# A change to a kernel

A Trainium2 kernel in Tile. Each change is traced through the code before it is run; then its result is given, and at the end why.

## The inputs

From the reference program:

~~~python
D_MODEL = 1024
BATCH = 1
SEQ = 2048
DEPTH = 1
DEC_BATCH = 8
DEC_SEQ = 4
PAST_LEN = 16384
PAGE_SIZE = 128
D_MIX = D_MODEL
GLA_HEADS = 4
GLA_DV = (D_MIX // 2) // GLA_HEADS
GLA_DK = GLA_DV // 2
GLA_KW = GLA_HEADS * GLA_DK
GLA_VW = GLA_HEADS * GLA_DV
GLA_GATE_RANK = 16
GLA_GATE_TAU = 16.0
SSD_INNER = D_MIX - GLA_VW
SSD_HEAD_DIM = 64
SSD_HEADS = SSD_INNER // SSD_HEAD_DIM
SSD_GROUPS = 2
SSD_STATE = 128
SSD_CONV = 4
SSD_CONV_CH = SSD_INNER + 2 * SSD_GROUPS * SSD_STATE
CHUNK = 64
MEM_LEN = 256
XA_HEADS = 4
XA_HEAD_DIM = D_MODEL // XA_HEADS
D_FF = -(-8 * D_MODEL // (3 * 256)) * 256
IN_SIZES = (GLA_KW, GLA_KW, GLA_VW, GLA_VW, GLA_GATE_RANK, SSD_INNER, SSD_CONV_CH, SSD_HEADS)
IN_COLS = sum(IN_SIZES)
EPS = 1e-6
kernel_name = 'hymba_gla_ssd_xmem_step'
~~~

The reference program's inputs, by name, type and shape:

~~~text
x_prompt: float32 [1, 2048, 1024]
x_sample: float32 [8, 4, 1024]
mem_prompt: float32 [1, 256, 1024]
state_gla: float32 [1, 8, 4, 64, 128]
state_ssm: float32 [1, 8, 8, 64, 128]
state_conv: float32 [1, 8, 3, 1024]
cache_mem_k: float32 [1, 8, 256, 4, 256]
cache_mem_v: float32 [1, 8, 256, 4, 256]
ln_mix_pre: float32 [1, 1024]
ln_mix_post: float32 [1, 1024]
w_in: float32 [1, 1024, 3096]
gla_gate_w2: float32 [1, 16, 256]
gla_gate_b: float32 [1, 256]
gla_norm_w: float32 [1, 128]
ssd_conv_w: float32 [1, 4, 1024]
ssd_conv_b: float32 [1, 1024]
ssd_dt_bias: float32 [1, 8]
ssd_A_log: float32 [1, 8]
ssd_D: float32 [1, 8]
ssd_norm_w: float32 [1, 512]
w_out: float32 [1, 1024, 1024]
ln_xa_pre: float32 [1, 1024]
ln_xa_post: float32 [1, 1024]
mem_norm_w: float32 [1, 1024]
w_xq: float32 [1, 1024, 1024]
w_xk: float32 [1, 1024, 1024]
w_xv: float32 [1, 1024, 1024]
w_xo: float32 [1, 1024, 1024]
ln_ffn_pre: float32 [1, 1024]
ln_ffn_post: float32 [1, 1024]
w_gate: float32 [1, 1024, 2816]
w_up: float32 [1, 1024, 2816]
w_down: float32 [1, 2816, 1024]
~~~

## The kernel

This version passes the check below. Parts that the changes do not touch are left out, as marked.

~~~python
from collections import deque
from contextlib import ExitStack
import numpy as np
import concourse.bass as bass
import concourse.tile as tile
from concourse import mybir
from concourse._compat import with_exitstack
from concourse.masks import make_identity
F32 = mybir.dt.float32
F32R = mybir.dt.float32r
I32 = mybir.dt.int32
AF = mybir.ActivationFunctionType
# ... lines 13 to 15 left out
P = 128
D = 1024
# ... lines 18 to 22 left out
FF = 2816
FT = FF // P
EPS = 1e-6
MEM = 256
AHEAD = 40
COLS = dict(gmix=KT, gxa=KT, gff=KT, gmem=KT, gate_b=2, glaw=1, convw=32, convb=8, dtb=8, alog=8, Dh=8, D=4, ssd_w=4)
def f(ap):
    return ap.bitcast(F32)
@with_exitstack
def hymba_kernel(ctx: ExitStack, tc: tile.TileContext, a: dict, o: dict, dbg: dict | None = None):
# ... lines 33 to 37 left out
    const = ctx.enter_context(tc.tile_pool(name="const", bufs=1))
    sctx = ctx.enter_context(ExitStack())
    samp = sctx.enter_context(tc.tile_pool(name="samp", bufs=1, side="right"))
    small = ctx.enter_context(tc.tile_pool(name="small", bufs=4))
    wctx = ctx.enter_context(ExitStack())
    wp = wctx.enter_context(tc.tile_pool(name="wp", bufs=2))
# ... lines 44 to 46 left out
    def mxt():
        return mx.tile([P, 512], F32, name="mx")
# ... lines 49 to 51 left out
    def step(q):
        while q:
            try:
                next(q[0])
                return
            except StopIteration:
                q.popleft()
# ... lines 59 to 61 left out
    NJ = seq // 256
# ... lines 63 to 85 left out
    last = [None]
    def wload(src, pieces=1, pool=None, raws=None):
        raw = (raws or wp).tile([P, 1024], F32, name="wraw", bufs=2)
        nc.sync.dma_start(out=raw, in_=src)
        hi, lo = ((pool or wp).tile([P, 1024], F32R, name=n, bufs=1 if pool else 3) for n in ("whi", "wlo"))
        w = 1024 // pieces
        with tc.high_priority(offset=AHEAD):
# ... lines 93 to 97 left out
    def three(ps, wh, wl, ah, al, start, stop, more=False):
        nc.tensor.matmul(ps, lhsT=wh, rhs=ah, start=start, stop=False, skip_group_check=more)
        nc.tensor.matmul(ps, lhsT=wh, rhs=al, start=False, stop=False, skip_group_check=more)
        nc.tensor.matmul(ps, lhsT=wl, rhs=ah, start=False, stop=stop, skip_group_check=more)
    def rstd_of(ss, n, width, rows=P, cols=1):
        ms = small.tile([P, 8], F32, name="ms")
        nc.vector.tensor_scalar(ms[:rows, :cols], ss, 1.0 / width, EPS, op0=ALU.mult, op1=ALU.add)
        rs = small.tile([P, 8], F32, name=n)
# ... lines 106 to 132 left out
        for j, ps in enumerate(pss):
# ... lines 134 to 148 left out
    def right_pool(name):
        return actx.enter_context(tc.tile_pool(name=name, bufs=1, side="right", reuse_waits="tile"))
# ... lines 151 to 159 left out
    def tokens(b):
# ... lines 161 to 167 left out
            sss = small.tile([P, 8], F32, name="ss")
# ... lines 169 to 177 left out
        ss = small.tile([P, 8], F32, name="ss")
# ... lines 179 to 192 left out
        rs = rstd_of(ss[:, 0:4], "rs", D, cols=4)
        if has_s:
            nc.vector.tensor_copy(rcol[:, 0:4], rs[:, 0:4])
        ps = mxt()
# ... lines 197 to 224 left out
        for kt in range(KT):
# ... lines 226 to 245 left out
    for _ in tokens(0):
# ... lines 247 to 253 left out
    ahead = const.tile([P, 8], F32, name="ahead")
# ... lines 255 to 274 left out
    wqk = tc.dram_tile([2, 4, P, 2, 512], F32, name="wqk")
    wvo = tc.dram_tile([2, 4, P, 2, 512], F32, name="wvo")
    kv = tc.dram_tile([2, 8, P, MEM], F32, name="kv")
    def memory():
      with ExitStack() as mctx:
        pm = mctx.enter_context(tc.tile_pool(name="pm", bufs=1, side="right"))
# ... lines 281 to 285 left out
        def load(q):
            r = mt_([P, 2, MEM], "memr", bufs=2)
            nc.scalar.dma_start(out=r, in_=a["memT"][q * 2 * P:(q + 1) * 2 * P].rearrange("(k p) m -> p k m", p=P))
            raws.append(r)
# ... lines 290 to 300 left out
        ss = mt_([P, 2], "mss")
# ... lines 302 to 311 left out
        rs = rstd_of(ss[:, 0:2], "rs", D, cols=2)
        ps = mxt()
# ... lines 314 to 320 left out
        for which, weights in enumerate((a["w_xk"], a["w_xv"])):
            for u in range(8):
                _, wh, wl = wload(weights[u], 2, pm if u % 2 else None, raws=pm)
# ... lines 324 to 333 left out
    wX = tc.dram_tile([3, 4, P, 4, 512], F32, name="wX")
# ... lines 335 to 351 left out
    def folds(which):
        pa2 = late["pa2"]
        def fold_qk(n, h, Kh, Kl):
            pss = [acct() for _ in range(2)]
            _, wh, wl = wload(a["w_xqT"][n, h])
# ... lines 357 to 368 left out
        def fold_vo(n, h, Vh, Vl):
            pss = [acct() for _ in range(2)]
            _, wh, wl = wload(a["w_xo"][n, h])
# ... lines 372 to 380 left out
        for h in range(4):
# ... lines 382 to 385 left out
            hi, lo = (pa2.tile([P, 2, MEM], F32R, name=n) for n in ("fh", "fl"))
# ... lines 387 to 392 left out
    def block(b):
# ... lines 394 to 403 left out
        def pieces(pss):
            if has_s:
                return [(pss[0][:, 0:272], 0, 272, False), (pss[1][:, 0:240], 272, 512, False), (pss[1][:, 240:272], 0, 32, True)]
            return [(pss[0], 0, 512, False)]
        def fm(u):
            _, wh, wl = w_first.pop() if w_first else wload(a["w_in_fm"][u])
# ... lines 410 to 418 left out
        def fm_narrow(u):
            raw = wp.tile([P, 1024], F32, name="wraw", bufs=2)
            nc.sync.dma_start(out=raw, in_=a["w_in_fm"][u])
            both = wp.tile([P, 1024], F32R, name="whi", bufs=3)
# ... lines 423 to 455 left out
        for pp, lo, hi, of_s in fm_narrow(12):
# ... lines 457 to 527 left out
        def tm(n):
            ps = [acct() for i in range(4)]
            psv = mxt() if has_s else None
            for u in range(4):
# ... lines 532 to 539 left out
                if has_s:
                    for kk in range(2):
                        kt = 2 * u + kk
                        g0 = (kt % 4) * 32
# ... lines 544 to 566 left out
        if has_s:
            side.append(s_turn(s_z, psv, pa.tile([P, 512], F32, name="xdt")[:NS]))
# ... lines 569 to 594 left out
        def ssd_first(c):
# ... lines 596 to 600 left out
            px = mxt()
# ... lines 602 to 632 left out
        def ssd_second(c, M, xdt, xw, xD, Bt):
# ... lines 634 to 651 left out
            ss = small.tile([P, 8], F32, name="ss")
            for g in range(2):
                junk = pa.tile([P, 256], F32, name="junk")
                nc.scalar.activation(junk, y[:, g * 256:(g + 1) * 256], AF.Square, accum_out=ss[:, g:g + 1])
            rs = rstd_of(ss[:, 0:2], "rs", 256, cols=2)
            for g in range(2):
                nc.vector.tensor_scalar(y[:, g * 256:(g + 1) * 256], y[:, g * 256:(g + 1) * 256], rs[:, g:g + 1], None, op0=ALU.mult)
            return y
        def chunks(first, second, tile0):
# ... lines 661 to 663 left out
            for c in range(NCH):
                if y is not None:
# ... lines 666 to 673 left out
        side.append(chunks(ssd_first, ssd_second, 4))
        step(side)
# ... lines 676 to 682 left out
        if b + 1 < NB:
            nxt.append(tokens(b + 1))
        q = pa2.tile([P, 2, BT], F32, name="q")
        k = pa2.tile([P, 2, BT], F32, name="k")
        for j in range(2):
            for pp, lo, hi, of_s in fm(8 + j):
                if of_s:
                    keep(s_q[:, j], pp, lo, hi, of_s)
                    continue
                nc.vector.scalar_tensor_tensor(q[:, j, lo:hi], pp, 0.125, dd[j][0][:, lo:hi], op0=ALU.mult, op1=ALU.mult)
# ... lines 693 to 695 left out
        for j in range(2):
            for pp, lo, hi, of_s in fm(10 + j):
                if of_s:
                    keep(s_k[:, j], pp, lo, hi, of_s)
                    continue
                nc.vector.tensor_tensor(k[:, j, lo:hi], pp, dd[j][1][:, lo:hi], op=ALU.mult)
# ... lines 702 to 717 left out
        def gla_first(c):
            cs = slice(c * CH, (c + 1) * CH)
# ... lines 720 to 734 left out
        def gla_second(c, am, kt_):
            cs = slice(c * CH, (c + 1) * CH)
# ... lines 737 to 753 left out
            for j in range(2):
                nc.vector.tensor_scalar(Sg[:, j], Sg[:, j], ebl[:, j, c:c + 1], None, op0=ALU.mult)
                nc.vector.scalar_tensor_tensor(Sg[:, j], pS[:, j * P:(j + 1) * P], el[:, j, c:c + 1], Sg[:, j], op0=ALU.mult, op1=ALU.add)
            ss = small.tile([P, 8], F32, name="ss")
            of = lambda h: po[h % 2][:, (h // 2) * P:(h // 2 + 1) * P]
            for h in range(4):
                nc.scalar.activation(v[c][:, h * P:(h + 1) * P], of(h), AF.Square, accum_out=ss[:, h:h + 1])
            rs = rstd_of(ss[:, 0:4], "rs", 128, cols=4)
            for h in range(4):
                y = gt[:, c, h * P:(h + 1) * P]
                nc.vector.scalar_tensor_tensor(y, of(h), rs[:, h:h + 1], y, op0=ALU.mult, op1=ALU.mult)
            return gt[:, c]
        side.append(chunks(gla_first, gla_second, 0))
        step(side)
    back.append(memory())
    step(back)
# ... lines 770 to 773 left out
    while side or last_folds:
        step(last_folds)
        step(side)
        step(last_folds)
# ... lines 778 to 782 left out
    hX = tc.dram_tile([seq, D], F32, name="hX")
    hXs = tc.dram_tile([NS, D], F32, name="hXs")
    sm2 = {}
    def sample_mixer():
      mixS, rsel, rmk = (sm2[n] for n in ("mixS", "rsel", "rmk"))
      with ExitStack() as mctx:
        pm = mctx.enter_context(tc.tile_pool(name="sm", bufs=1, side="right", reuse_waits="tile"))
# ... lines 790 to 797 left out
        blk = mt_([NS, NS], "blk")
        nc.vector.tensor_copy(blk.rearrange("p (r t) -> p r t", t=4), rsel.unsqueeze(2).broadcast_to([NS, NR, 4]))
        bm = mt_([NS, NS], "bm")
        nc.vector.tensor_tensor(bm, blk, triu[:NS, :NS], op=ALU.mult)
# ... lines 802 to 809 left out
        def stacked(shape, name, src, at, lo):
            t = mt_(shape, name, F32R)
            for g in at:
                nc.scalar.activation(t[32 * g:32 * g + 32], src, AF.Copy)
            nc.vector.tensor_tensor(t[32 * lo:32 * lo + 32], src, f(t)[0:32], op=ALU.subtract)
# ... lines 815 to 834 left out
        for i in range(8):
            c4 = cvs[:, i].rearrange("p (r t) -> p r t", t=4)
            nc.vector.tensor_scalar(c4, s_xbc[:, i, :, 0:4], convw[:, i, 0:1], convb[:, i:i + 1], op0=ALU.mult, op1=ALU.add)
            for j in range(1, 4):
                nc.vector.scalar_tensor_tensor(c4, s_xbc[:, i, :, j:j + 4], convw[:, i, j:j + 1], c4, op0=ALU.mult, op1=ALU.add)
        sxc = cvs
        silu(s_z, s_g, sxc)
        def sample_ssd():
# ... lines 843 to 847 left out
            nc.vector.tensor_tensor(dA, dt, ahead[:NS], op=ALU.mult)
# ... lines 849 to 853 left out
            nc.tensor.matmul(ps[0:NS, 8:16], lhsT=blk, rhs=dA, start=True, stop=True)
# ... lines 855 to 858 left out
            nc.vector.tensor_tensor(wd, ll, lc, op=ALU.subtract)
# ... lines 860 to 881 left out
            nc.vector.tensor_tensor(M, ps[0:NS, 0:256].rearrange("p (h t) -> p h t", t=NS), lc.unsqueeze(2).broadcast_to([NS, 8, NS]), op=ALU.subtract)
# ... lines 883 to 922 left out
            nc.vector.tensor_tensor(y, pyi[0:64, 0:256], y, op=ALU.add)
# ... lines 924 to 928 left out
            for g in range(2):
                for j in range(2):
                    nc.vector.scalar_tensor_tensor(yF[:, g, j], sxc[:, 2 * g + j], Dw[:, 2 * g + j:2 * g + j + 1], ps[:, j * 64 + g * NS:j * 64 + (g + 1) * NS], op0=ALU.mult, op1=ALU.add)
# ... lines 932 to 945 left out
            for r in range(NR):
# ... lines 947 to 954 left out
                nc.vector.tensor_tensor(so, so, ps, op=ALU.add)
                nc.gpsimd.dma_start(out=o["ssm_s"][r], in_=so)
                yield
        def sample_gla():
            b = mt_([P, 2, NS], "gb")
            pss = []
            for j in range(2):
                ps = mxt()
                nc.tensor.matmul(ps[:, 0:NS], lhsT=w2[:, j * P:(j + 1) * P], rhs=s_sp[0:16], start=True, stop=True)
                pss.append(ps)
            logsig(b, pss, mt_([P, 2, NS], "lsg"), NS)
            for j in range(2):
                nc.vector.tensor_tensor_scan(b[:, j], rst, b[:, j], 0.0, op0=ALU.mult, op1=ALU.add)
# ... lines 968 to 974 left out
            nc.vector.tensor_tensor(e3.rearrange("p j (r t) -> p j r t", t=4), b4[:, :, :, 3:4].broadcast_to([P, 2, NR, 4]), b4, op=ALU.subtract)
# ... lines 976 to 1002 left out
            ot = mt_([P, P], "got")
            ss = small.tile([P, 8], F32, name="ss")
            nc.scalar.activation(ot, po[:, 0:P], AF.Square, accum_out=ss[:, 0:1])
            rs = rstd_of(ss[:, 0:1], "rs", P)
            nc.vector.tensor_scalar(ot, po[:, 0:P], rs[:, 0:1], None, op0=ALU.mult)
# ... lines 1008 to 1017 left out
            for r in range(NR):
# ... lines 1019 to 1024 left out
                for h in range(4):
                    j, rows = h // 2, slice((h % 2) * 64, (h % 2) * 64 + 64)
                    nc.vector.scalar_tensor_tensor(Gr[rows, j], Gr[rows, j], ebl[rows, j, r:r + 1], ps[rows, h * P:(h + 1) * P], op0=ALU.mult, op1=ALU.add)
# ... lines 1028 to 1030 left out
        yield from sample_ssd()
        yield from sample_gla()
    def residual(parts, ss, rows, xs, of=None):
        st = small.tile([P, 8], F32, name="st", bufs=2)
        nc.vector.tensor_tensor(st[:rows, 0:1], ss[:rows, 0:1], ss[:rows, 1:2], op=ALU.add)
        rs = rstd_of(st[:rows, 0:1], "rs", D, rows=rows)
        for m, x, s in zip(parts, xs, of or parts):
            nc.vector.scalar_tensor_tensor(m[:rows], s[:rows], rs[:rows, 0:1], x[:rows], op0=ALU.mult, op1=ALU.add)
# ... lines 1039 to 1042 left out
    half = lambda t: [t[:, 0:512], t[:, 512:1024]]
    def s_proj(units, act, out, ss, gain):
        for n in range(2):
            ps = mxt()
            for u in range(4):
                w = ps_.tile([P, 1024], F32, name="sraw", bufs=2)
                nc.sync.dma_start(out=w, in_=units[n, u])
                for kk in range(2):
                    kt = 2 * u + kk
                    g0 = (kt % 4) * 32
                    nc.tensor.matmul(ps[g0:g0 + 32], lhsT=act[:, kt], rhs=w[:, kk * 512:(kk + 1) * 512], start=kt < 4, stop=kt >= 4,
                                     tile_position=(0, g0))
                yield
            sl = slice(n * 512, (n + 1) * 512)
            fold(out[:, sl], ps)
            if ss is not None:
                nc.scalar.activation(ps[:NS], out[:, sl], AF.Square, accum_out=ss[:NS, n:n + 1])
                ga = post_gain(ps_, "ga", gain, n)
                nc.vector.tensor_tensor(out[:, sl], out[:, sl], ga[:NS], op=ALU.mult)
    def s_T(src, gain, scale):
        t = ps_.tile([P, KT, NS], F32, name="sT", bufs=2)
        ps = mxt()
        for kt in range(KT):
            nc.tensor.transpose(ps[:, kt * NS:(kt + 1) * NS], src[:, kt * P:(kt + 1) * P], ident[:NS, :NS])
        pv = ps[:, 0:KT * NS].rearrange("p (k t) -> p k t", t=NS)
        if gain is not None:
            nc.vector.tensor_tensor(t, pv, gain.unsqueeze(2).broadcast_to([P, KT, NS]), op=ALU.mult)
# ... lines 1070 to 1074 left out
    def samples():
        nonlocal ps_
        yield from sample_mixer()
        with tc.tile_pool(name="ps", bufs=1, side="right", reuse_waits="tile") as ps_:
            for st in (s_mix, s_query, s_attend, s_out):
                yield from st()
    def s_mix():
        m = ps_.tile([NS, D], F32, name="s_h")
        ss = small.tile([P, 8], F32, name="s_sq", bufs=1)
        yield from s_proj(a["w_out"], sm2["mixS"], m, ss, "ln_mix_post")
        x = ps_.tile([NS, D], F32, name="s_x")
        nc.scalar.dma_start(out=x, in_=a["xs"])
        residual([m], ss, NS, [x])
        hn = ps_.tile([NS, D], F32, name="s_x")
        ss = small.tile([P, 8], F32, name="ss")
        nc.scalar.activation(hn, m, AF.Square, accum_out=ss[:NS, 0:1])
        rs = rstd_of(ss[:NS, 0:1], "rs", D, rows=NS)
        nc.vector.tensor_scalar(hn, m, rs[:NS, 0:1], None, op0=ALU.mult)
# ... lines 1093 to 1096 left out
    def s_query():
        q = ps_.tile([NS, D], F32, name="s_x")
        yield from s_proj(a["w_xq"], sv["hT"], q, None, None)
# ... lines 1100 to 1102 left out
    def s_attend():
# ... lines 1104 to 1121 left out
        nc.scalar.activation(p, psc[:, 0:MEM], AF.Exp, bias=nm[:, 0:1], accum_out=sm[:, 0:1])
# ... lines 1123 to 1125 left out
        ps = mxt()
# ... lines 1127 to 1145 left out
        ps = mxt()
# ... lines 1147 to 1152 left out
    def s_out():
        m = ps_.tile([NS, D], F32, name="s_x")
        ss = small.tile([P, 8], F32, name="s_sq", bufs=1)
        yield from s_proj(a["w_xo"], sv["oT"], m, ss, "ln_xa_post")
        residual([m], ss, NS, [sv["h"]])
# ... lines 1158 to 1166 left out
    pf, praw, pst = (ctx.enter_context(tc.tile_pool(name=n, bufs=1, reuse_waits="tile")) for n in ("pf", "praw", "pst"))
    rctx, xctx = (ctx.enter_context(ExitStack()) for _ in range(2))
    rp = rctx.enter_context(tc.tile_pool(name="rx", bufs=1, reuse_waits="tile"))
    px = xctx.enter_context(tc.tile_pool(name="px", bufs=1, side="right", reuse_waits="tile"))
    RW = 2048
    pg = pd = samp2 = s_f = None
    posts = []
    def tick():
        for g in list(posts):
            try:
                next(g)
            except StopIteration:
                posts.remove(g)
    NU = FT // 2
    xp = tc.dram_tile([7, NJ, P, 512], F32, name="xp")
# ... lines 1182 to 1184 left out
    aT = tc.dram_tile([NJ, P, NU, 512], F32, name="aT")
    wT = tc.dram_tile([4, P, NU, 512], F32, name="wT")
    yp = tc.dram_tile([NJ, P, 2048], F32, name="yp")
    BLOCKS = [list(range(j, min(j + 3, NJ))) for j in range(0, NJ, 3)]
    PARTS = [(0, 2), (2, 3), (5, 3), (8, 3)]
    AT = {"C11": 0, "C12": 1, "C21": 2, "C22": 3}
    KEEP = {"p0": "C11", "p2": "C12", "p3": "C22"}
    def stage():
        return pst.tile([P, 1024], F32, name="st", bufs=3)
    chain, seen = {}, [None]
    def pin(loose=False):
# ... lines 1196 to 1198 left out
        while k and traced[k - 1] is not seen[0]:
            k -= 1
            new.append(traced[k])
# ... lines 1202 to 1208 left out
    def sums(w, b1, b2, t):
        b = lambda t, i: t[:, i * w:(i + 1) * w]
        nc.vector.tensor_tensor(b(t, 0), b(b2, 0), b(b1, 0), op=ALU.subtract)
        nc.vector.tensor_tensor(b(t, 1), b(b2, 1), b(t, 0), op=ALU.subtract)
        yield
        nc.vector.tensor_tensor(b(b2, 0), b(b2, 1), b(b2, 0), op=ALU.subtract)
        nc.vector.tensor_tensor(b(b1, 1), b(b1, 1), b(t, 1), op=ALU.subtract)
    def pieces(w, b1, b2, t, dst):
        def put(i, t, at):
            nc.gpsimd.dma_start(out=dst(i), in_=t[:, at * w:(at + 1) * w])
        put(0, b1, 0)
        put(1, b1, 1)
        put(5, b2, 1)
        for _ in sums(w, b1, b2, t):
            put(3, t, 0)
            put(2, t, 1)
            yield
        put(4, b2, 0)
        put(6, b1, 1)
    def sample_chunk():
# ... lines 1229 to 1231 left out
        for half in range(2):
            h = pg.tile([P, D], F32, name="h", bufs=1)
            nc.sync.dma_start(out=h[:cw], in_=hXs[half * cw:(half + 1) * cw])
            yield
            yield
            ss = small.tile([P, 8], F32, name="ss")
            for n in range(2):
                junk = mxt()
                nc.scalar.activation(junk[:cw], h[:cw, n * 512:(n + 1) * 512], AF.Square, accum_out=ss[:cw, n:n + 1])
            nc.vector.tensor_tensor(ss[:cw, 2:3], ss[:cw, 0:1], ss[:cw, 1:2], op=ALU.add)
            rs = rstd_of(ss[:cw, 2:3], "rs", D, rows=cw)
            yield
            nc.vector.tensor_scalar(h[:cw], h[:cw], rs[:cw, 0:1], None, op0=ALU.mult)
# ... lines 1245 to 1249 left out
            nc.vector.tensor_tensor(t[half][:, 0:2 * w].rearrange("p (k t) -> p k t", t=cw), ps[:, 0:2 * w].rearrange("p (k t) -> p k t", t=cw),
                                    gff.unsqueeze(2).broadcast_to([P, KT, cw]), op=ALU.mult)
        yield from pieces(w, *t, lambda i: xps[i])
    def weight_sums(src, dst, u):
        b1, b2, t = (stage() for _ in range(3))
        for n, b in enumerate((b1, b2)):
# ... lines 1256 to 1258 left out
        for _ in sums(512, b1, b2, t):
# ... lines 1260 to 1263 left out
        nc.gpsimd.dma_start(out=dst[3][:, u], in_=b1[:, 512:1024])
        yield
    TURN = [0, 1, 3, 2, 5, 4, 6]
    class Unit:
        def __init__(self, src, n):
            self.w = n * P
            self.q = src(praw.tile([P, 2048], F32, name="raw", bufs=2))
            self.t, self.got = {}, {}
# ... lines 1272 to 1276 left out
        def hi(self, i):
            if i == 1:
                self.op("S1", 2, 3, ALU.add)
            if i == 3:
                self.op("S2", "S1", 0, ALU.subtract)
            if i == 2:
                self.op("S4", 1, "S2", ALU.subtract)
            if i == 5:
                self.op("S3", 0, 2, ALU.subtract)
# ... lines 1286 to 1289 left out
            hi, lo = s[:, 0:w], s[:, 512:512 + w]
            h3, l3 = (x.rearrange("p (k c) -> p k c", c=P) for x in (hi, lo))
            nc.scalar.activation(h3, v, AF.Copy)
            self.got[i] = hi, lo
            return lambda: nc.vector.tensor_tensor(l3, v, f(h3), op=ALU.subtract)
    def unit_x(src, j):
        def load(raw):
            nc.sync.dma_start(out=raw, in_=src[j])
            v = raw.rearrange("p (h u e t) -> p h u e t", h=2, e=2, t=P)
            return [v[:, i // 2, :, i % 2] for i in range(4)]
        return Unit(load, 4)
    def unit_g(u, m):
        def load(raw):
            nc.sync.dma_start(out=raw, in_=a["w_gu"][m, u].rearrange("p q c -> p (q c)"))
            return [raw[:, i * 512:(i + 1) * 512].rearrange("p (k c) -> p k c", c=P) for i in range(4)]
        return Unit(load, 4)
    def unit_d(p, j):
        u0, n = PARTS[p]
        def load(raw):
            r = raw[:, 0:n * 512]
            nc.sync.dma_start(out=r, in_=aT[j][:, u0:u0 + n].rearrange("p u c -> p (u c)"))
            v = r.rearrange("p (u e h t) -> p u e h t", e=2, h=2, t=P)
            return [v[:, :, i % 2, i // 2] for i in range(4)]
        return Unit(load, n)
# ... lines 1314 to 1342 stand in the diff
                    return
                made[0] += 1
                inside[k] = self.k, i
# ... lines 1346 to 1356 stand in the diff
        def part(i, k0, k1):
            def load(t):
                v = t[:, 0:(k1 - k0) * 512]
                nc.sync.dma_start(out=v.rearrange("p (k c) -> p k c", c=512), in_=srcs[i][:, k0:k1])
# ... lines 1361 to 1368 stand in the diff
        w = n * P + ws
        by = lambda r: r[:, 0:4 * w].rearrange("p (k w) -> p k w", w=w)
        def part(i, n0, n1):
            def load(t):
                v = t[:, 0:(n1 - n0) * 512]
                nc.sync.dma_start(out=v.rearrange("p (j c) -> p j c", c=512), in_=xp[i, js[n0]:js[n0] + n1 - n0].rearrange("j p c -> p j c"))
                return v.rearrange("p (j k c) -> p k j c", k=4, c=P), lambda r: by(r)[:, :, n0 * P:n1 * P].rearrange("p k (j c) -> p k j c", c=P)
            return load
        def sample_part(i):
            def load(t):
                v = t[:, 0:4 * ws]
                nc.sync.dma_start(out=v, in_=xps[i])
# ... lines 1381 to 1387 stand in the diff
        gain[src] = pool.tile([P, D], F32, name="ga")
        nc.sync.dma_start(out=gain[src], in_=a[src].broadcast_to([P, D]))
    def rows(j, m):
        return slice((2 * j + m) * P, (2 * j + m + 1) * P)
    def add_rows(t, src):
        nc.gpsimd.dma_start(out=t, in_=src, accum_op=ALU.add)
    def rstd_rows(ss):
        st = small.tile([P, 8], F32, name="sq3", bufs=4)
        nc.vector.tensor_tensor(st[:, 0:1], ss[:, 0:1], ss[:, 1:2], op=ALU.add)
        return rstd_of(st[:, 0:1], "rs", D)
    def scaled(y, rs, ga):
        nc.vector.scalar_tensor_tensor(y, y, rs[:, 0:1], ga, op0=ALU.mult, op1=ALU.mult)
    def pause(n):
        for _ in range(n):
            yield
    def quads(j, post, squares):
        y, ss, both = {}, {}, {}
        def ev(name, ps):
            m, n = divmod(AT[KEEP.get(name, name)], 2)
            if m not in y:
                y[m] = px.tile([P, D], F32, name="y", bufs=5)
                if squares:
                    ss[m] = small.tile([P, 8], F32, name="sq2", bufs=8)
            t = half(y[m])[n]
            if name in KEEP or name == "C21":
                nc.scalar.copy(t, ps)
            else:
                nc.vector.tensor_tensor(t, ps, t, op=ALU.add)
            if name in KEEP:
                return
            if squares:
                later.append(lambda: nc.scalar.activation(mxt(), t, AF.Square, accum_out=ss[m][:, n:n + 1]))
            if name in ("C12", "C21"):
                posts.append(post(j, m, y[m], ss.get(m), both))
        return ev
    def turned(u, by=None):
        ps = [mxt(), mxt()]
        for kt in range(KT):
            nc.tensor.transpose(ps[kt // 4][:, kt % 4 * P:(kt % 4 + 1) * P], u[:, kt * P:(kt + 1) * P], ident)
        for n in range(2):
            d = half(u)[n]
            if by is None:
# ... lines 1430 to 1432 left out
                    nc.scalar.activation(d[:, kk * P:(kk + 1) * P], ps[n][:, kk * P:(kk + 1) * P], AF.Copy, scale=by[:, kk:kk + 1])
            else:
                nc.vector.tensor_tensor(d.rearrange("p (k t) -> p k t", t=P), ps[n].rearrange("p (k t) -> p k t", t=P),
                                        by[:, 4:8].unsqueeze(2).broadcast_to([P, 4, P]), op=ALU.mult)
    def after_rows(j, m, y, ss, ga, x):
        yield
        yield
# ... lines 1440 to 1460 stand in the diff
    def after_scores(j, m, y, *_):
        yv = y.rearrange("p (h m) -> p h m", m=MEM)
        sm = small.tile([P, 8], F32, name="sm")
        nm = small.tile([P, 8], F32, name="nm")
        yield
        nc.vector.tensor_reduce(nm[:, 0:4], yv, axis=mybir.AxisListType.X, op=ALU.max, negate=True)
        for h0 in (0, 2):
            yield
            for hd in (h0, h0 + 1):
                nc.scalar.activation(yv[:, hd], yv[:, hd], AF.Exp, bias=nm[:, hd:hd + 1], accum_out=sm[:, hd:hd + 1])
        yield
        nc.vector.reciprocal(sm[:, 0:4], sm[:, 0:4])
        u = px.tile([P, D], F32, name="u", bufs=3)
        for hd in (1, 3, 0, 2):
            t = u[:, hd * MEM:(hd + 1) * MEM]
            if hd % 2:
                nc.vector.tensor_scalar(t, yv[:, hd], sm[:, hd:hd + 1], None, op0=ALU.mult)
            else:
                nc.scalar.activation(t, yv[:, hd], AF.Copy, scale=sm[:, hd:hd + 1])
        yield
        yield
        turned(u)
# ... lines 1483 to 1494 stand in the diff
            if i not in sg:
                sg[i] = pg.tile([P, 384], F32, name="sg", bufs=5)
            t = sg[i][:, 0:w]
            if name in KEEP:
                nc.scalar.copy(t, ps[:, 0:w])
            elif name == "C21":
                nc.scalar.activation(t, ps[:, 0:w], AF.Silu)
            else:
                nc.vector.tensor_tensor(t, ps[:, 0:w], t, op=ALU.add)
                later.append(lambda: nc.scalar.activation(t, t, AF.Silu))
        return ev
    def evac_up(sg, w, blk, u):
        t3 = {}
        js = BLOCKS[blk]
        n = len(js)
        og = pg.tile([P, 1536], F32, name="og")[:, 0:n * 512].rearrange("p (j q c) -> p j q c", q=4, c=P)
        by = lambda x: x[:, 0:n * P].rearrange("p (j c) -> p j c", c=P)
        def ev(name, ps):
# ... lines 1513 to 1519 left out
            if name != "C21":
                t = t3[name]
                nc.vector.tensor_tensor(t[:, 0:w], ps[:, 0:w], t[:, 0:w], op=ALU.add)
            nc.vector.tensor_tensor(og[:, :, i], by(t), by(s), op=ALU.mult)
            if w > n * P:
                nc.vector.tensor_tensor(s_f[:, 2 * u + i // 2, i % 2], t[:, n * P:w], s[:, n * P:w], op=ALU.mult)
            if name == "C21":
                nc.gpsimd.dma_start(out=aT[js[0]:js[0] + n, :, u].rearrange("j p c -> p j c"), in_=og.rearrange("p j q c -> p j (q c)"))
        return ev
    def after_down(j, m, y):
        add_rows(y, yp[j][:, m * D:(m + 1) * D])
        yield from pause(6)
        ss = small.tile([P, 8], F32, name="sq2", bufs=8)
        for n in range(2):
            nc.scalar.activation(mxt(), half(y)[n], AF.Square, accum_out=ss[:, n:n + 1])
        yield
        rs = rstd_rows(ss)
        yield
        scaled(y, rs, gain["ln_ffn_post"])
# ... lines 1539 to 1545 stand in the diff
        def ev(name, ps):
            m, n = divmod(AT[KEEP.get(name, name)], 2)
            if m not in y:
                y[m] = pd.tile([P, D], F32, name="y", bufs=7)
            t = half(y[m])[n]
            if name in KEEP or name == "C21":
                if z:
                    nc.vector.tensor_tensor(t, ps, half(z[m])[n], op=ALU.add)
                else:
                    nc.scalar.copy(t, ps)
            else:
# ... lines 1557 to 1569 stand in the diff
                    nc.gpsimd.dma_start(out=yp[j][:, m * D:(m + 1) * D], in_=y[m], **(dict(accum_op=ALU.add) if p else {}))
        return ev
    def samples_down():
        m = pd.tile([P, D], F32, name="m")[:NS]
# ... lines 1574 to 1594 stand in the diff
            yield
            nc.scalar.activation(ps[:NS], t, AF.Square, accum_out=ss[:NS, n:n + 1])
            yield
            nc.vector.tensor_tensor(t, t, half(gain["ln_ffn_post"])[n][:NS], op=ALU.mult)
            yield
        h = pd.tile([P, D], F32, name="y", bufs=7)[:NS]
        nc.sync.dma_start(out=h, in_=hXs)
        yield
        yield
        residual([m], ss, NS, [h])
        yield
        nc.sync.dma_start(out=o["ys"], in_=m[:NS])
        yield
    passes = [(kind, 0, list(range(NJ))) for kind in "osv"]
    passes += [("g", b, [(u, m) for u in range(NU) for m in range(2)]) for b in range(len(BLOCKS))]
    passes += [("d", p, list(range(NJ))) for p in range(len(PARTS))]
    RATES = {"o": (0, 9), "s": (0, 9), "v": (0, 0), "g": (5, 4), "d": (0, 8)}
    rate, due = [0, 0], [0, 0]
    aux = deque()
    flat2 = lambda w: w.rearrange("n u p k c -> n u p (k c)")
# ... lines 1615 to 1627 stand in the diff
            k, g, _ = work[n]
            kind, i, _ = passes[k]
            units[n] = unit_g(*g) if kind == "g" else unit_d(i, g) if kind == "d" else unit_x({"o": mixT, "s": xq, "v": pT}[kind], g)
    def enter(k):
        nonlocal pg, pd
        kind, i, _ = passes[k]
        rate[:] = RATES[kind]
        if kind == "o":
            gain_row(px, "ln_mix_post")
            for u in range(4):
                aux.append(weight_sums(lambda n, u=u: flat2(wqk)[n, u], wX[1], u))
        if kind == "s":
            for u in range(4):
                aux.append(weight_sums(lambda n, u=u: flat2(wvo)[n, u], wX[2], u))
        if kind == "v":
            gain_row(px, "ln_xa_post")
        if kind == "g":
            if i == 0:
                pg = fctx.enter_context(tc.tile_pool(name="pg", bufs=1, reuse_waits="tile"))
            for u in range(NU):
                if u % (len(BLOCKS) - 1) == i:
                    aux.append(weight_sums(lambda n, u=u: a["w_down"][n, u], wT, u))
        if kind == "d" and i == 0:
            fctx.close()
            pd = ctx.enter_context(tc.tile_pool(name="pd", bufs=1, reuse_waits="tile"))
            gain_row(pd, "ln_ffn_post")
            aux.append(samples_down())
            ring[:] = 8, pd
            made[0] = 7
    def leave_attention():
        nonlocal samp2, s_f
        xctx.close()
        samp2 = ctx.enter_context(tc.tile_pool(name="samp2", bufs=1, side="right", reuse_waits="tile"))
# ... lines 1661 to 1663 left out
        s_f = samp2.tile([P, FT, 2, NS // 2], F32, name="s_f")
        back.append(samples())
        back.append(sample_chunk())
    def before_loads(k):
        kind, i, _ = passes[k]
        if kind != "d":
            drain(aux)
        if kind == "g" and i + 2 == len(BLOCKS):
# ... lines 1672 to 1674 left out
    def change_rooms():
        nonlocal rp, RW
        rctx.close()
        RW = 1536
        made[0] = 0
        inside.clear()
        rp = ctx.enter_context(tc.tile_pool(name="rf", bufs=1, reuse_waits="tile"))
    order = []
    for n, (k, _, _) in enumerate(work):
        first = [(n, 0)]
        if n:
            first.insert(0 if begins[n] and k in (XG, GD) else 1, (n - 1, 6))
        order += first + [(n, i) for i in TURN[1:6]]
    order.append((len(work) - 1, 6))
    NAMES = {0: "p0", 1: "C11", 2: "p2", 3: "p3", 4: "C22", 5: "C12", 6: "C21"}
    fctx = ctx.enter_context(ExitStack())
    seen[0] = nc.cur_bb.bb.instructions[len(nc.cur_bb.bb.instructions) - 1]
    ahead_ = 4
    lo = [None]
    def part(e):
        if lo[0]:
            lo[0]()
            lo[0] = None
            n, i = order[e - 1]
            if i == 6:
                load_unit(n + 2)
# ... lines 1701 to 1722 stand in the diff
        if i == 0:
            cur = n
            if begins[n]:
                if coming:
# ... lines 1727 to 1751 stand in the diff
            banks[n, "B"] = accB.tile([P, 512], F32, name="accB")
        if i == 3:
            banks[n, "C"] = accC.tile([P, 512], F32, name="accC")
# ... lines 1755 to 1768 stand in the diff
        evs[n](NAMES[i], ps)
        todo, later[:] = list(later), []
# ... lines 1771 to 1782 stand in the diff
                due[1] -= 10
                step(aux)
        pin()
        due[0] += rate[0]
        while due[0] >= 10:
            due[0] -= 10
            step(back)
        pin(True)
        if samp2 is None and k == XG and not posts:
            leave_attention()
    while posts:
        tick()
# ... lines 1795 to 1807 left out
def layout(i):
# ... lines 1809 to 1823 left out
    return {
# ... lines 1825 to 1832 left out
        "ln_mix_post": i["ln_mix_post"], "ln_xa_post": i["ln_xa_post"], "ln_ffn_post": i["ln_ffn_post"],
        "w_in_fm": _fm(np.concatenate([wx, wq, wk, spec], axis=1)), "w_in_tm": _tm(np.concatenate([wz, wg, wv], axis=1)),
        "gla_gate_w2": i["gla_gate_w2"][0],
        "w_out": _tm(i["w_out"][0]), "w_xq": _tm(i["w_xq"][0]), "w_xqT": _tm(np.ascontiguousarray(i["w_xq"][0].T)), "w_xk": _fm(i["w_xk"][0]), "w_xv": _fm(i["w_xv"][0]),
        "w_xo": _tm(i["w_xo"][0]), "w_gu": np.stack([_quads(i["w_gate"][0]), _quads(i["w_up"][0])]), "w_down": _tm(i["w_down"][0]),
# ... lines 1838 to 1851 left out
def kernel(**inputs):
    import concourse.bacc as _bacc
    from concourse.bass_utils import run_bass_kernel_spmd as _run
# ... lines 1855 to 1858 left out
    for name, v in layout(inputs).items():
        arr = np.ascontiguousarray(v)
        arrays[f"in_{name}_dram"] = arr
        ins[name] = nc.dram_tensor(f"in_{name}_dram", arr.shape, mybir.dt.from_np(arr.dtype), kind="ExternalInput").ap()
    for name, shape in out_shapes(seq).items():
        outs[name] = nc.dram_tensor(f"out_{name}_dram", shape, F32, kind="ExternalOutput").ap()
# ... lines 1865 to 1867 left out
    got = r.results[0]
    return tuple(np.ascontiguousarray(t) for t in unlay({n: got[f"out_{n}_dram"] for n in outs}, seq))
~~~

## The check

Each version is built for the chip and then run in the instruction-level simulator with its race detector on. The run must end, and the outputs must be finite and agree with the reference within bounds. A version can fail by a data race, a semaphore race, a deadlock, NaN or inf, wrong values, a read of memory that it has not written, or a refusal by the build. The simulator fills memory that was never written with NaN and refuses most reads of bytes that still belong to an earlier tile. Tile gives a tile its slot at its first write; tiles of one tag take their slots in the order in which the code first writes them, while other ready work may be reordered; a deadlock over slots is found when the kernel is built.

## Change 1, to the kernel above

~~~diff
--- before.py
+++ after.py
@@ -1314,29 +1314,20 @@
     made, ring = [0], [7, None]
     inside, spent = {}, set()
     class Pieces:
-        def __init__(self, k, loads):
-            self.k, self.at, self.full = k, {}, set()
+        def __init__(self, k, loads, w, ahead):
+            self.k, self.w, self.at, self.full = k, w, {}, set()
             self.flat = [(i, n + 1 == len(loads[i]), ld) for i in TURN for n, ld in enumerate(loads[i])]
             self.n, self.lo, self.q = 0, None, deque()
+            for _ in range(ahead):
+                self.load()
         def load(self):
             n = self.n + len(self.q)
             if n < len(self.flat):
                 self.q.append(self.flat[n][2](stage()))
-        def smaller(self):
-            if self.lo:
-                self.lo()
-                self.lo = None
-                i, end, _ = self.flat[self.n - 1]
-                if end:
-                    self.full.add(i)
-                self.load()
-        def done(self):
-            return self.n == len(self.flat) and not self.lo
-        def step(self):
-            self.smaller()
+        def larger(self):
             if self.n == len(self.flat):
                 return
-            i, _, _ = self.flat[self.n]
+            i, end, _ = self.flat[self.n]
             if i not in self.at:
                 k = made[0] % ring[0]
                 if k in inside and inside[k] not in spent:
@@ -1346,11 +1337,27 @@
                 r = (ring[1] if k == 7 else rp).tile([P, 2 * RW], F32R, name=f"r{k}")
                 self.at[i] = r[:, 0:RW], r[:, RW:2 * RW]
             v, at = self.q.popleft()
-            hi, l = (at(r) for r in self.at[i])
+            hi, lo = (at(r) for r in self.at[i])
             nc.scalar.activation(hi, v, AF.Copy)
-            self.lo = lambda: nc.vector.tensor_tensor(l, v, f(hi), op=ALU.subtract)
             self.n += 1
-    def res_w(w, t, u0, n):
+            def smaller():
+                nc.vector.tensor_tensor(lo, v, f(hi), op=ALU.subtract)
+                if end:
+                    self.full.add(i)
+                self.load()
+            self.lo = smaller
+        def smaller(self):
+            if self.lo:
+                self.lo()
+                self.lo = None
+        def step(self):
+            self.larger()
+            self.smaller()
+        def done(self):
+            return self.n == len(self.flat)
+        def moving(self, i, k):
+            return [r[:, k * self.w:(k + 1) * self.w] for r in self.at[i]]
+    def pieces_w(k, w, t, u0, n):
         wd = lambda h, e: w[h, u0:u0 + n, :, e * 512:(e + 1) * 512].rearrange("u p c -> p u c")
         ts = lambda i: t[i][:, u0:u0 + n]
         srcs = [wd(0, 0), wd(0, 1), ts(1), ts(0), ts(2), wd(1, 1), ts(3)]
@@ -1361,8 +1368,8 @@
                 return v, lambda r: r[:, k0 * 512:k1 * 512]
             return load
         cuts = [(0, 2), (2, n)] if n > 2 else [(0, n)]
-        return [[part(i, *c) for c in cuts] for i in range(7)], 512
-    def res_g(blk):
+        return Pieces(k, [[part(i, *c) for c in cuts] for i in range(7)], 512, 3)
+    def pieces_g(k, blk):
         js = BLOCKS[blk]
         n = len(js)
         ws = NS // 2 if blk == len(BLOCKS) - 1 else 0
@@ -1381,7 +1388,7 @@
                 return v.rearrange("p (k c) -> p k c", c=ws), lambda r: by(r)[:, :, n * P:w]
             return load
         cuts = [(0, 2), (2, n)] if n > 2 else [(0, n)]
-        return [[part(i, *c) for c in cuts] + ([sample_part(i)] if ws else []) for i in range(7)], w
+        return Pieces(k, [[part(i, *c) for c in cuts] + ([sample_part(i)] if ws else []) for i in range(7)], w, 2 if k == XG else 3)
     gain = {}
     later = []
     def gain_row(pool, src):
@@ -1440,21 +1447,28 @@
         rs = rstd_rows(ss)
         yield
         scaled(y, rs, gain[ga])
-        add_rows(y, x[rows(j, m)])
-        yield from pause(4)
+        if x is None:
+            add_rows(y, hX[rows(j, m)])
+            yield from pause(4)
+        else:
+            nc.vector.tensor_tensor(y, y, x, op=ALU.add)
         nc.gpsimd.dma_start(out=hX[rows(j, m)], in_=y)
+        if x is not None:
+            yield
         s2 = small.tile([P, 8], F32, name="ss")
         for n in range(2):
             nc.scalar.activation(mxt(), half(y)[n], AF.Square, accum_out=s2[:, n:n + 1])
         yield
         rs = rstd_rows(s2)
         yield
-        u = px.tile([P, D], F32, name="u", bufs=3)
+        u = px.tile([P, D], F32, name="u", bufs=3) if x is None else x
         nc.scalar.activation(u, y, AF.Copy, scale=rs[:, 0:1])
         yield
         return u
     def after_mix(j, m, y, ss, _):
-        u = yield from after_rows(j, m, y, ss, "ln_mix_post", a["x"])
+        x = px.tile([P, D], F32, name="u", bufs=3)
+        nc.sync.dma_start(out=x, in_=a["x"][rows(j, m)])
+        u = yield from after_rows(j, m, y, ss, "ln_mix_post", x)
         turned(u)
         yield
         nc.gpsimd.dma_start(out=xq[j][:, m * D:(m + 1) * D], in_=u)
@@ -1483,12 +1497,24 @@
         yield
         nc.gpsimd.dma_start(out=pT[j][:, m * D:(m + 1) * D], in_=u)
     def after_values(j, m, y, ss, both):
-        u = yield from after_rows(j, m, y, ss, "ln_xa_post", hX)
+        u = yield from after_rows(j, m, y, ss, "ln_xa_post", None)
         turned(u, gff)
         both[m] = u
-        if m:
-            yield
-            yield from pieces(512, both[0], u, stage(), lambda i: xp[i, j])
+        yield
+        def put(i, t, at):
+            nc.gpsimd.dma_start(out=xp[i, j], in_=t[:, at * 512:(at + 1) * 512])
+        if m == 0:
+            put(1, u, 1)
+            put(0, u, 0)
+            return
+        put(5, u, 1)
+        t, b1 = stage(), both[0]
+        for _ in sums(512, b1, u, t):
+            put(3, t, 0)
+            put(2, t, 1)
+            yield
+        put(6, b1, 1)
+        put(4, u, 0)
     def evac_gate(sg, w):
         def ev(name, ps):
             i = AT[KEEP.get(name, name)]
@@ -1539,7 +1565,25 @@
         add_rows(y, hX[rows(j, m)])
         yield from pause(5)
         nc.gpsimd.dma_start(out=o["y"][rows(j, m)], in_=y)
-    def evac_d(p, j, z, h):
+    def after_direct(j, m, y, ss, h, last):
+        if not last:
+            yield
+        if last:
+            nc.scalar.activation(mxt(), half(y)[0], AF.Square, accum_out=ss[:, 0:1])
+            nc.vector.tensor_tensor(half(y)[1], half(y)[1], half(gain["ln_ffn_post"])[1], op=ALU.mult)
+            rs = rstd_rows(ss)
+            nc.vector.tensor_tensor(half(y)[0], half(y)[0], half(gain["ln_ffn_post"])[0], op=ALU.mult)
+            for n in (1, 0):
+                t = half(y)[n]
+                nc.vector.scalar_tensor_tensor(t, t, rs[:, 0:1], half(h)[n], op0=ALU.mult, op1=ALU.add)
+                nc.sync.dma_start(out=o["y"][rows(j, m), n * 512:(n + 1) * 512], in_=t)
+            return
+        rs = rstd_rows(ss)
+        yield
+        scaled(y, rs, gain["ln_ffn_post"])
+        nc.vector.tensor_tensor(y, y, h, op=ALU.add)
+        nc.sync.dma_start(out=o["y"][rows(j, m)], in_=y)
+    def evac_d(p, j, z, h, last):
         y = {}
         final = p == len(PARTS) - 1
         ss = [small.tile([P, 8], F32, name="sq2", bufs=8) for _ in range(2)] if z else None
@@ -1557,13 +1601,12 @@
                 nc.vector.tensor_tensor(t, ps, t, op=ALU.add)
             if name in KEEP:
                 return
-            if z:
-                nc.scalar.activation(mxt() if name == "C22" else ps, t, AF.Square, accum_out=ss[m][:, n:n + 1])
-                nc.vector.tensor_tensor(t, t, half(gain["ln_ffn_post"])[n], op=ALU.mult)
+            end = last and name == "C21"
+            if z and not end:
+                later.append(lambda: nc.scalar.activation(mxt(), t, AF.Square, accum_out=ss[m][:, n:n + 1]))
             if name in ("C12", "C21"):
                 if z:
-                    residual([y[m]], ss[m], P, [h[m]])
-                    nc.sync.dma_start(out=o["y"][rows(j, m)], in_=y[m])
+                    posts.append(after_direct(j, m, y[m], ss[m], h[m], end))
                 elif final:
                     posts.append(after_down(j, m, y[m]))
                 else:
@@ -1574,21 +1617,24 @@
         ss = small.tile([P, 8], F32, name="s_sq", bufs=1)
         ws = deque()
         def load(i):
-            if i < 2 * FT:
-                n, kt = divmod(i, FT)
-                w = pd.tile([P, 512], F32, name="w", bufs=3)
-                nc.sync.dma_start(out=w, in_=a["w_down"][n, kt // 2, :, (kt % 2) * 512:(kt % 2 + 1) * 512])
+            if i < 2 * NU:
+                w = stage()
+                nc.sync.dma_start(out=w, in_=a["w_down"][i // NU, i % NU])
                 ws.append(w)
         load(0)
         load(1)
         yield
+        yield
         for n in range(2):
             ps = mxt()
             for kt in range(FT):
-                load(n * FT + kt + 2)
+                if kt % 2 == 0:
+                    load(n * NU + kt // 2 + 2)
                 g0 = (kt % 4) * 32
-                nc.tensor.matmul(ps[g0:g0 + 32], lhsT=s_f[:, kt].rearrange("p h t -> p (h t)"), rhs=ws.popleft(),
+                nc.tensor.matmul(ps[g0:g0 + 32], lhsT=s_f[:, kt].rearrange("p h t -> p (h t)"), rhs=half(ws[0])[kt % 2],
                                  start=kt < 4, stop=kt >= FT - 4, tile_position=(0, g0))
+                if kt % 2:
+                    ws.popleft()
                 yield
             t = m[:, n * 512:(n + 1) * 512]
             fold(t, ps)
@@ -1615,13 +1661,13 @@
     work = [(k, g, len(gs) - n) for k, (_, _, gs) in enumerate(passes) for n, g in enumerate(gs)]
     begins = [n == 0 or work[n - 1][0] != k for n, (k, _, _) in enumerate(work)]
     XG, GD = 3, 3 + len(BLOCKS)
-    def stays(k):
+    def pieces_of(k):
         kind, i, _ = passes[k]
         if kind == "g":
-            return res_g(i)
+            return pieces_g(k, i)
         if kind == "d":
-            return res_w(a["w_down"], wT, *PARTS[i])
-        return res_w(*{"o": (a["w_out"], wX[0]), "s": (flat2(wqk), wX[1]), "v": (flat2(wvo), wX[2])}[kind], 0, 4)
+            return pieces_w(k, a["w_down"], wT, *PARTS[i])
+        return pieces_w(k, *{"o": (a["w_out"], wX[0]), "s": (flat2(wqk), wX[1]), "v": (flat2(wvo), wX[2])}[kind], 0, 4)
     units = {}
     def load_unit(n):
         if n < len(work):
@@ -1701,22 +1747,14 @@
         if e < len(order):
             n, i = order[e]
             lo[0] = units[n].hi(i)
-    def pieces_of(k):
-        loads, width[k] = stays(k)
-        p = Pieces(k, loads)
-        for _ in range(2 if k == XG else 3):
-            p.load()
-        return p
-    width = {}
     now, coming = pieces_of(0), None
     load_unit(0)
     load_unit(1)
-    for e in range(ahead_):
+    for e in range(7):
         now.step()
-        now.step()
-        part(e)
+        if e < ahead_:
+            part(e)
     evs, banks, held = {}, {}, {}
-    z = h = None
     for e, (n, i) in enumerate(order):
         k, g, left = work[n]
         kind, b, gs = passes[k]
@@ -1727,25 +1765,31 @@
                     now, coming = coming, None
                 enter(k)
             held[n] = now
-            w = width[k]
+            w = now.w
             if kind == "g":
                 if g[1] == 0:
                     sg = {}
                 evs[n] = evac_gate(sg, w) if g[1] == 0 else evac_up(sg, w, b, g[0])
             elif kind == "d":
-                if n + 1 == len(work):
-                    z, h = [stage(), stage()], [stage(), pd.tile([P, D], F32, name="m")]
+                z = h = None
+                if n + 2 >= len(work):
+                    if n + 2 == len(work):
+                        k8 = made[0] % 8
+                        r = f((ring[1] if k8 == 7 else rp).tile([P, 2 * RW], F32R, name=f"r{k8}"))
+                        rooms = [r[:, c * D:(c + 1) * D] for c in range(3)] + [pd.tile([P, D], F32, name="m")]
+                        rooms += [stage() for _ in range(3)] + [pd.tile([P, D], F32, name="y", bufs=7)]
+                    z, h = [rooms.pop(0), rooms.pop(0)], [rooms.pop(0), rooms.pop(0)]
                     for m in range(2):
                         nc.sync.dma_start(out=z[m], in_=yp[g][:, m * D:(m + 1) * D])
                         nc.sync.dma_start(out=h[m], in_=hX[rows(g, m)])
-                evs[n] = evac_d(b, g, z, h)
+                evs[n] = evac_d(b, g, z, h, n + 1 == len(work))
             else:
                 evs[n] = quads(g, *{"o": (after_mix, True), "s": (after_scores, False), "v": (after_values, True)}[kind])
             if left == 2 and k + 1 < len(passes):
                 before_loads(k)
                 coming = pieces_of(k + 1)
         nt = PARTS[b][1] if kind == "d" else 4
-        w = width[k]
+        w = held[n].w
         if i == 0:
             banks[n, "A"] = accA.tile([P, 512], F32, name="accA")
         if i == 1:
@@ -1755,14 +1799,14 @@
         ps = banks[n, {1: "B", 3: "C", 5: "C"}.get(i, "A")]
         while i not in held[n].full:
             held[n].step()
-        (sh, sl), (rh, rl) = units[n].got[i], held[n].at[i]
+        sh, sl = units[n].got[i]
         start = i in (0, 1, 3)
         for kt in range(nt):
-            ks, c = slice(kt * P, (kt + 1) * P), slice(kt * w, (kt + 1) * w)
-            three(ps[:, 0:w], sh[:, ks], sl[:, ks], rh[:, c], rl[:, c], start and kt == 0, kt == nt - 1, not start)
+            ks = slice(kt * P, (kt + 1) * P)
+            three(ps[:, 0:w], sh[:, ks], sl[:, ks], *held[n].moving(i, kt), start and kt == 0, kt == nt - 1, not start)
         if i == 6 and n + 1 < len(work) and begins[n + 1] and k + 1 == XG:
             change_rooms()
-            for _ in range(4):
+            for _ in range(2):
                 coming.step()
         if left == 1:
             spent.add((k, i))
@@ -1771,12 +1815,16 @@
         for fn in todo:
             fn()
         part(e + ahead_)
-        p = coming if work[cur][2] == 1 and work[cur][0] + 1 != XG else now if begins[cur] else None
+        p = coming if work[cur][2] == 1 else now if begins[cur] else None
+        if p and p is coming and work[cur][0] + 1 == XG:
+            p = None
         if p:
-            p.step()
-            if k == XG and begins[cur]:
+            p.larger()
+        tick()
+        if p:
+            p.smaller()
+            if p.k == XG:
                 p.step()
-        tick()
         if kind == "d" or not coming and now.done():
             due[1] += rate[1]
             while due[1] >= 10:
~~~

### Trace

1. Inventory in diff order.
 - `Pieces`: constructor now takes `w, ahead` and preloads `stage()` tiles; `step` splits into `larger` (ACT) and `smaller` (DVE); `moving` slices r tiles.
 - `pieces_w`, `pieces_g`: return `Pieces`, ahead 3 (2 for XG).
 - `after_rows`/`after_mix`: `x` is loaded by sync DMA into a `u` tile (px, bufs=3), added on DVE, and reused as `u`.
 - `after_values`: its own `put` order for xp.
 - `after_direct`, `evac_d`: output tail for the last two units.
 - `samples_down`: weights move from pd tag `w` (bufs=3) to `stage()`, tag `st`, bufs=3.
 - Main loop: 7 initial steps, `rooms` for z/h, `p.larger(); tick(); p.smaller()`, 2 steps at `change_rooms`.

2. `Pieces`. Does an early return in `larger` lose a piece? The return precedes `self.q.popleft()`, so nothing is lost. `lo`, `v`, `hi`, `end` are locals of one call, so the closure is fresh each time. Every `larger` is followed by `smaller` before another `larger`. `full` gets i only after the DVE write is traced, and the loop `while i not in held[n].full` stands before `moving`. Closed.

3. `u` slots in `after_mix`. Unit events run n0, (n-1)6, 1, 3, 2, 5, 4, period 7. The m=0 post starts at event 5 and m=1 at event 8. The x tile lives nine ticks: 5..13, 8..16, 12..20, 15..23. Live at 12: three; at 15: three; at 19: three. bufs=3 suffices. ACT writes `u = x` after the DVE add has read x; same tile, so Tile orders it.

4. `after_values`. m=0 sends pieces 1 and 0; m=1 sends 5, then 3 and 2 at the `sums` yield, then 6 and 4. `sums` rewrites `b2` half 0 and `b1` half 1 after that yield; piece 1 was read from b1 earlier in program order, and tile tracking holds the overwrite. The values match the old `pieces`. With the pause of 4, u is taken at tick 10: m=0 at event 14..20, m=1 at 17..20, next at 21. Closed.

5. `rooms`. RW is 1536, so r holds 3072 columns = 3·D, and the slices 0..2 fit. Which slot is k8? If part 0 places its seven tiles before `enter`, parts 1 to 3 take made 7..27, and made=28 gives k8=4. Its last tenant was made=20, the end of part 2, no longer read. Unit 6 gets z=[r0,r1], h=[r2,m]; unit 7 gets z=[st,st], h=[st,y]. Tag `m`: `samples_down` needs about 56 resumptions at 0.8 per event, finished long before event 210.

6. pd `y`, bufs=7. `after_down` takes 14 ticks. At unit 7's first event: unit 4's m=1, unit 5's two, unit 6's two, the room, unit 7's m=0: seven. Unit 7's m=1 comes three events later, after unit 4's m=1 and unit 6's m=0 are traced out. It fits.

7. `after_direct`. Squares are queued in `later` and flushed before `tick()`. For the final C21, half 0's square is issued inside the post and half 1's at C22; the gain multiplies follow each square. `t*gain*rs + h` equals `scaled` plus h. Correct numerically.

8. `samples_down` and tag `st`. The shape is right: `w_down[n,u]` is [P,1024], and `half(ws[0])[kt % 2]` is 512 wide. Who else holds `st`? `Pieces` does, three ahead, in the same d passes. The gate reads `if kind == "d" or not coming and now.done()`: outside d, aux users of `stage()` run only when no pieces are pending; in d they run regardless. Formerly `samples_down` used its own tag.

9. Count for part 0. Rate 8 gives 0.8 resumption per event. S1 loads 0 and 1, S2 is empty, S3..S24 are n=0 kt0..21, S25..S27 the tail, S28 is n=1 kt0. Unit 0 of GD lacks the preceding 6, so unit j begins at event 7j-1: unit 6 (left==2) at 41, unit 7 at 48. By event 41 about 32 or 33 resumptions are done, that is kt 4 or 5 of n=1. The loads reach i=15, with 13, 14, 15 in the three slots.

10. At event 41 `coming = pieces_of(k + 1)` writes P1, P2, P3 next in tag order. S34 (kt6) traces load 16, S36 load 17, and S38 (kt10), near event 47, issues the matmul reading tile 16. Tag order is 13, 14, 15, P1, P2, P3, 16. Tile 16 gets a slot only when P1 is released.

11. Who releases P1? `coming` is stepped only when `work[cur][2] == 1`, from event 48: `p.larger()` (ACT copy) and `p.smaller()` (DVE). Both are traced after the kt10 matmul and after event 48's own matmuls and evacuation. In trace order, the sample matmul waits on load 16, load 16 on P1's copies, and those copies on ACT and DVE work that evacuates PE results behind the sample matmul. That is a cycle.

12. Can reordering break it? P1's destination is r7 in pd, with no earlier tenant, so free scheduling could hoist its ACT and DVE copies. But `pin()` is called after `step(aux)` and appears to record traced instructions into `chain`; its body is left out. If it fixes engine order, no hoisting is possible. The gate in step 8 fits a design where stage users must not interleave.

13. Other places. The 7 and 2 initial steps are topped up by the `while` loop. XG is stepped three pieces deep through `begins[cur]`. Both look sound.

14. Weighing. Arithmetic, shapes and the `u`, `y` and r rooms hold. The one serious finding is tag `st` shared by `samples_down` and part 1's preloads around events 41 to 48, a slot cycle in traced order. It would be met when the kernel is built, and its certainty depends on the unprinted `pin`. The forecast is a deadlock over `st` slots.

Verdict before the run: it deadlocks (chance of passing: 32 in 100).

### Result

The version deadlocked.

~~~text
DeadlockException: Deadlock detected!
Tile st_24303 (needed by I-24304, InstDMACopy from kernel.py::1622) is waiting for a slot of tag 'st' (without tag= or offset=, a tile's tag is its name) of pool 'pst' (bufs=3); all of that tag's slots are held by st_24283, st_24285, st_24287.
Tile s_24385 (needed by I-24386, InstActivation from kernel.py::1292) is waiting for a slot of tag 's' (without tag= or offset=, a tile's tag is its name) of pool 'pf' (bufs=4); all of that tag's slots are held by s_24329, s_24344, s_24354, s_24370.
If the tiles on a line above must be live at the same time, raise bufs= for their tag or give some of them another tag.
  line 1913, in kernel: with tile.TileContext(nc) as tc:
~~~

## Trying a fix

Steps 9 to 11 found it: st_24283, st_24285 and st_24287 fit `coming`'s three preloads, and st_24303 is the next load of `samples_down`. The `s_24385` line is likely the stalled PE queue behind it. The weights need slots of their own; tag `w` in `pd` is the earlier room.

~~~diff
--- before.py
+++ after.py
@@ -1618,7 +1618,8 @@
         ws = deque()
         def load(i):
-            if i < 2 * NU:
-                w = stage()
-                nc.sync.dma_start(out=w, in_=a["w_down"][i // NU, i % NU])
+            if i < 2 * FT:
+                n, kt = divmod(i, FT)
+                w = pd.tile([P, 512], F32, name="w", bufs=3)
+                nc.sync.dma_start(out=w, in_=a["w_down"][n, kt // 2, :, (kt % 2) * 512:(kt % 2 + 1) * 512])
                 ws.append(w)
         load(0)
@@ -1629,11 +1630,8 @@
             ps = mxt()
             for kt in range(FT):
-                if kt % 2 == 0:
-                    load(n * NU + kt // 2 + 2)
+                load(n * FT + kt + 2)
                 g0 = (kt % 4) * 32
-                nc.tensor.matmul(ps[g0:g0 + 32], lhsT=s_f[:, kt].rearrange("p h t -> p (h t)"), rhs=half(ws[0])[kt % 2],
+                nc.tensor.matmul(ps[g0:g0 + 32], lhsT=s_f[:, kt].rearrange("p h t -> p (h t)"), rhs=ws.popleft(),
                                  start=kt < 4, stop=kt >= FT - 4, tile_position=(0, g0))
-                if kt % 2:
-                    ws.popleft()
                 yield
             t = m[:, n * 512:(n + 1) * 512]
~~~

For its slot, load i+2 now waits only for the matmul on tile i-1, traced before it, so no part's preload can stand between them in tag order. Three tiles of 512 fp32 columns cost 6 KiB per partition, the amount `pd` held in the passing version, so space should suffice. The remaining risk is the new tail, `rooms` and `after_direct`, whose slots the scheduler may not have reached: seven live `y` tiles fit exactly. That leaves a moderate risk. Chance of passing: 80 in 100.

The patched version passed the check.

The run confirms that giving the sample weights their own tag `w` in `pd` clears the slot ring, and that the tail of `rooms` and `after_direct` passes with seven `y` slots; the patched version was not run on a chip. The patch cures the fault. It gives up the change's 1024-column weight loads in `samples_down` for the earlier 512-column ones. The rest of the change stays.

## Why change 1 failed

The rule comes from the message and the stated slot rule: the tiles of one tag take slots in first-write order, and a slot frees only after its tile's last use. Before the change, `samples_down` drew from tag `w` of `pd`, whose slots its own earlier matmuls released, so a preload of `Pieces` could not stand in front of its next load in tag order. What fixes the engine order is not printed; `pin`, most of whose lines are left out, may do it.

On a chip. The build stops while the instructions are being ordered, so no program exists and nothing reaches a chip.

The trace in hindsight. The forecast was right, by the true cause. Steps 9 to 11 decided it, and their tag order matches the message's holders and the refused load.

Step 13 is false where it says "XG is stepped three pieces deep". XG preloads 2 and takes two steps per event while its first unit is current, through `p.larger()`, `p.smaller()` and the extra `p.step()`.

Step 11 closed the ring through work "that evacuates PE results"; the message adds a link through the `s` tiles of `hi`. A ScalarE copy into the next `s` tile waits for matmuls that read the four held ones. If the engines keep the traced order, those matmuls stand behind the sample matmul, and the copy out of the first preload stands behind that ScalarE copy. Step 12 rested on `pin` and says that its body is left out; a few of its lines are printed, but not the ones that would fix an order. The result settles its doubt, since no reordering escaped. The trace named no second fault, and the run of the patched version showed none.

To carry over. When buffers are moved onto a tag that other code also uses, list the first writes of that tag in code order. Then check that the release of the slot each tile needs does not depend, through data, slots or engine order, on work that itself waits for that tile. A release traced later is not a fault by itself; it is one when it closes such a ring.
